# A change to a kernel

A Trainium2 kernel in Tile. Each change is traced through the code before it is run; then its result is given, and at the end why.

## The inputs

From the reference program:

~~~python
D_MODEL = 1024
BATCH = 1
SEQ = 4096
DEPTH = 1
DEC_BATCH = 1
DEC_SEQ = 32
PAST_LEN = 1024
CHUNK = 64
D_MIX = 2 * D_MODEL
SSD_WIDTH = D_MODEL
SSD_HEAD_DIM = 64
SSD_HEADS = SSD_WIDTH // SSD_HEAD_DIM
SSD_GROUPS = 2
SSD_STATE = 128
SSD_CONV_W = 4
SSD_CHUNK = CHUNK
CONV_DIM = SSD_WIDTH + 2 * SSD_GROUPS * SSD_STATE
GMLP_WIDTH = D_MIX - SSD_WIDTH
GMLP_GROUPS = 8
GMLP_GROUP_DIM = GMLP_WIDTH // GMLP_GROUPS
GMLP_CHUNK = 128
D_IN_PROJ = SSD_WIDTH + CONV_DIM + SSD_HEADS + 3 * GMLP_WIDTH
EPS = 1e-6
kernel_name = "hybrid_ssd_gmlp_stream_step"
_drawn_inputs = setup_inputs
def setup_inputs(seed: int = 0) -> dict:
    key = jax.random.key(seed)
    ks = jax.random.split(key, 24)
    f32 = jnp.float32
    nrm = lambda k, s: jax.random.normal(k, s, dtype=f32)
    dt0 = jnp.exp(jax.random.uniform(ks[10], (DEPTH, SSD_HEADS), dtype=f32,
                                     minval=np.log(1e-3), maxval=np.log(1e-1)))
    return {
        "x_prompt": nrm(ks[0], (BATCH, SEQ, D_MODEL)),
        "x_sample": nrm(ks[1], (DEC_BATCH, DEC_SEQ, D_MODEL)),
        "state_conv": nrm(ks[2], (DEPTH, DEC_BATCH, SSD_CONV_W - 1, CONV_DIM)),
        "state_ssm": 0.1 * nrm(ks[3], (DEPTH, DEC_BATCH, SSD_HEADS, SSD_HEAD_DIM, SSD_STATE)),
        "c_prompt": nrm(ks[4], (BATCH, D_MODEL)),
        "c_sample": nrm(ks[5], (DEC_BATCH, D_MODEL)),
        "w_ada": 0.3 * D_MODEL ** -0.5 * nrm(ks[6], (DEPTH, D_MODEL, 3 * D_MODEL)),
        "b_ada": 0.01 * nrm(ks[7], (DEPTH, 3 * D_MODEL)),
        "g_pre": 1.0 + 0.1 * nrm(ks[8], (DEPTH, D_MODEL)),
        "g_post": 1.0 + 0.1 * nrm(ks[9], (DEPTH, D_MODEL)),
        "w_in": D_MODEL ** -0.5 * nrm(ks[11], (DEPTH, D_MODEL, D_IN_PROJ)),
        "conv_w": SSD_CONV_W ** -0.5 * nrm(ks[12], (DEPTH, SSD_CONV_W, CONV_DIM)),
        "conv_b": 0.01 * nrm(ks[13], (DEPTH, CONV_DIM)),
        "dt_bias": dt0 + jnp.log(-jnp.expm1(-dt0)),
        "a_log": jnp.log(jax.random.uniform(ks[14], (DEPTH, SSD_HEADS), dtype=f32, minval=1.0, maxval=16.0)),
        "d_skip": 1.0 + 0.1 * nrm(ks[15], (DEPTH, SSD_HEADS)),
        "g_v": 1.0 + 0.1 * nrm(ks[16], (DEPTH, GMLP_WIDTH)),
        "beta_v": 0.01 * nrm(ks[17], (DEPTH, GMLP_WIDTH)),
        "w_s": GMLP_CHUNK ** -0.5 * nrm(ks[18], (DEPTH, GMLP_GROUPS, GMLP_CHUNK, GMLP_CHUNK)),
        "b_s": 1.0 + 0.1 * nrm(ks[19], (DEPTH, GMLP_GROUPS, GMLP_CHUNK)),
        "w_out": D_MIX ** -0.5 * nrm(ks[20], (DEPTH, D_MIX, D_MODEL)),
    }
def setup_inputs(seed=0):
    import zlib
    import numpy as np
    out = dict(_drawn_inputs(seed))
    spreads = {}
    factors = {'g_post': 3.05, 'conv_b': 2.952, 'd_skip': 8.0, 'beta_v': 5.798, 'b_s': 4.925}
    for name, (base, spread) in spreads.items():
        noise = np.random.default_rng([zlib.crc32(name.encode()), seed]).standard_normal(out[name].shape)
        drawn = base * np.exp(spread * noise) if base else spread * noise
        out[name] = __import__('jax').numpy.asarray(drawn.astype(out[name].dtype))
    for name, factor in factors.items():
        out[name] = (out[name] * factor).astype(out[name].dtype)
    return out
~~~

## The kernel

This version passes the check below. Parts that the changes do not touch are left out, as marked.

~~~python
import itertools
import math
from contextlib import ExitStack
import concourse.bass as bass
import concourse.tile as tile
from concourse import mybir
from concourse._compat import with_exitstack
from concourse.masks import make_identity
F32 = mybir.dt.float32
F16 = mybir.dt.float16
BF16 = mybir.dt.bfloat16
I32 = mybir.dt.int32
# ... lines 13 to 15 left out
P = 128
DM = 1024
KT = DM // P
HD = 64
NH = 16
EPS = 1e-6
B23 = float(2 ** 23)
# ... lines 23 to 30 stand in the diff
    def __init__(self, name, idx, x, y, T, Q):
        self.name, self.idx, self.x, self.y, self.T, self.Q = name, idx, x, y, T, Q
        self.nch = T // Q
@with_exitstack
def hybrid_step_kernel(ctx: ExitStack, tc: tile.TileContext, io: dict, out: list):
    nc = tc.nc
    (y_p, y_s, conv_p, ssm_p, conv_s, ssm_s, v_s_out) = out
    x_p = io["x_prompt"][0]
    x_s = io["x_sample"][0]
    w_in = io["w_in"][0]
    w_out = io["w_out"][0]
    w_ada = io["w_ada"][0]
    SEQ = x_p.shape[0]
    T = 512
    NB = SEQ // T
    SB = min(3, NB - 1)
    TS = x_s.shape[0]
    const = ctx.enter_context(tc.tile_pool(name="const", bufs=1))
    wk = ctx.enter_context(tc.tile_pool(name="wk", bufs=1))
    psp = ctx.enter_context(tc.tile_pool(name="psp", bufs=8, space=bass.MemoryType.PSUM))
    dram = ctx.enter_context(tc.tile_pool(name="dram", bufs=1, space=bass.MemoryType.DRAM))
    def psum(name="ps"):
        return psp.tile([P, 512], F32, tag="ps", name=name)
    def big(name):
        return wk.tile([P, DM], F32, tag="big", name=name, bufs=7)
    def wslot(shape, dt, name):
        return wk.tile(shape, dt, tag="w", name=name, bufs=5)
    def tmp2(st, name):
        return wk.tile([P, st.T], F32, tag="t2" + st.name, name=name, bufs=4 if st is prompt else 2)
    def small(shape, name, dt=F32, bufs=2):
        return wk.tile(shape, dt, tag="sm_" + name, name=name, bufs=bufs)
    pend = []
    clk = [0, 0]
    def later(lag, fn, *args):
        if lag == 0:
            fn(*args)
            return
        clk[1] += 1
        pend.append((clk[0] + lag, clk[1], fn, args))
# ... lines 70 to 77 left out
    def drain():
        while pend:
            tick()
    def newton(dst, t, yi, a):
        nc.vector.tensor_single_scalar(yi, t.bitcast(I32), 1, op=ALU.logical_shift_right)
        nc.vector.tensor_scalar(yi, yi, -1.0, RSQRT_MAGIC, op0=ALU.mult, op1=ALU.add)
        y = yi.bitcast(F32)
        for it in range(3):
            nc.vector.tensor_mul(a, y, y)
            nc.vector.tensor_mul(a, a, t)
            nc.vector.tensor_scalar(a, a, -0.5, 1.5, op0=ALU.mult, op1=ALU.add)
            nc.vector.tensor_mul(dst if it == 2 else y, y, a)
    def pow2_of_ssq(ss, shape, tag, s_out, inv_out=None):
        h = small(shape, tag + "_h", I32, bufs=1)
        nc.vector.tensor_scalar_max(h.bitcast(F32), ss, 2.0 ** -60)
        nc.vector.tensor_single_scalar(h, h, 24, op=ALU.logical_shift_right)
        nc.vector.tensor_scalar(s_out.bitcast(I32), h, -B23, 204.0 * B23, op0=ALU.mult, op1=ALU.add)
        if inv_out is not None:
            nc.vector.tensor_scalar(inv_out.bitcast(I32), h, B23, 50.0 * B23, op0=ALU.mult, op1=ALU.add)
    ident = const.tile([P, P], F32, name="ident")
# ... lines 98 to 103 stand in the diff
    nc.gpsimd.affine_select(tri, ones, pattern=[[1, P]], compare_op=ALU.is_ge, fill=0.0,
                            base=0, channel_multiplier=-1)
# ... lines 106 to 153 stand in the diff
        later(lag, phase_a_norm, st, ssq, then)
    def phase_a_norm(st, ssq, then):
        t = small([P, st.nch], "rs_t" + st.name)
        nc.vector.tensor_scalar(t[0:st.Q], ssq[0:st.Q], 1.0 / DM, EPS, op0=ALU.mult, op1=ALU.add)
        r = small([P, st.nch], "rs_r" + st.name)
        rs = r[0:st.Q]
        yi = small([P, st.nch], "rs_y" + st.name, I32)[0:st.Q]
        a = small([P, st.nch], "rs_a" + st.name)[0:st.Q]
        newton(rs, t[0:st.Q], yi, a)
        for c in range(st.nch):
            xt = st.nxt[c][0:st.Q]
            nc.vector.tensor_scalar(xt, xt, rs[:, c:c + 1], None, op0=ALU.mult)
        if then is not None:
            then()
    def phase_a_tail(st, lags=None):
        hT = wk.tile([P, 2, KT, st.T], F16, tag="hT" + st.name, name="hT" + st.name,
                     bufs=2 if st is prompt else 1)
        st.hN = hT
        for kt in range(KT):
            if lags is None:
                phase_a_kt(st, hT, st.nxt, kt)
# ... lines 175 to 203 stand in the diff
                                   op0=ALU.add, op1=ALU.mult)
    bnd = const.tile([P, 2, KT], F32, name="bnd")
    bnd2 = const.tile([P, 2, KT], F32, name="bnd2")
    nc.vector.tensor_scalar(bnd, gcol, math.sqrt(DM), None, op0=ALU.mult)
    nc.vector.tensor_single_scalar(bnd.bitcast(I32), bnd.bitcast(I32), 0x7FFFFFFF, op=ALU.bitwise_and)
    nc.vector.tensor_single_scalar(bnd2.bitcast(I32), scol.bitcast(I32), 0x7FFFFFFF, op=ALU.bitwise_and)
    nc.vector.tensor_tensor(bnd, bnd, bnd2, op=ALU.add)
    bmx = const.tile([P, 1], F32, name="bmx")
    nc.vector.tensor_reduce(bmx, bnd, axis=AX.XY, op=ALU.max)
    ps = psum("ps_bmx")
    nc.tensor.transpose(ps[0:1, 0:P], bmx, ident)
    bm1 = const.tile([1, 1], F32, name="bm1")
    nc.vector.tensor_reduce(bm1, ps[0:1, 0:P], axis=AX.X, op=ALU.max)
    nc.vector.tensor_scalar_max(bm1, bm1, 2.0 ** -40)
    ps = psum("ps_bm1")
    nc.tensor.matmul(ps[:, 0:1], ones[0:1, :], bm1, start=True, stop=True)
    e_i = const.tile([P, 1], I32, name="e_i")
    nc.vector.tensor_copy(e_i.bitcast(F32), ps[:, 0:1])
    nc.vector.tensor_single_scalar(e_i, e_i, 23, op=ALU.logical_shift_right)
    a_sc = const.tile([P, 1], F32, name="a_sc")
    a_inv = const.tile([P, 1], F32, name="a_inv")
    nc.vector.tensor_scalar(a_sc.bitcast(I32), e_i, -B23, (127.0 + 14 + 127) * B23, op0=ALU.mult, op1=ALU.add)
# ... lines 226 to 232 stand in the diff
    offs = ([OFF_B + i * P for i in range(2)] + [OFF_C + i * P for i in range(2)] +
            [OFF_X + i * P for i in range(8)] + [OFF_Z + i * P for i in range(8)] +
            [OFF_U + i * P for i in range(8)] + [OFF_G + i * P for i in range(8)])
    w_dram = [dram.tile([P, 2 * KT * P], F16, name=f"wd{j}", tag=f"wd{j}") for j in range(NS)]
    v_dram = [dram.tile([P, 2048], F16, name=f"vd{j}", tag=f"vd{j}") for j in range(8)]
    o_dram = [dram.tile([P, 2048], F16, name=f"od{j}", tag=f"od{j}") for j in range(16)]
    w_in_v = w_in.rearrange("(kt p) n -> p kt n", p=P)
    def ssq_total(cols_ap, n, tag):
        ps = psum("ps_ssq")
        for i in range(n):
            nc.tensor.matmul(ps[:, 0:1], ones, cols_ap[:, i:i + 1], start=(i == 0), stop=(i == n - 1))
        return ps[:, 0:1]
    def split_w(dst_hi, dst_lo, wf, s):
        nc.scalar.activation(dst_hi, wf, AF.Identity, scale=s)
        nc.vector.scalar_tensor_tensor(dst_lo, wf, s, dst_hi, op0=ALU.mult, op1=ALU.subtract)
    def wtile(j, first):
        wt = wslot([P, 2, KT, P], F16, "wt")
        if not first:
            nc.sync.dma_start(out=wt.rearrange("p a k c -> p (a k c)"), in_=w_dram[j])
            return wt
        wf = wslot([P, KT, P], F32, "wf")
        nc.sync.dma_start(out=wf, in_=w_in_v[:, :, offs[j]:offs[j] + P])
        ss = small([P, 1], "wss")
        nc.scalar.activation(wt[:, 0].bitcast(BF16), wf, AF.Square, accum_out=ss)
        s = small([P, 1], "wsc")
        pow2_of_ssq(ssq_total(ss, 1, "w"), [P, 1], "wp", s, scw[:, j:j + 1])
        nc.vector.tensor_scalar(scw[:, j:j + 1], scw[:, j:j + 1], a_inv, None, op0=ALU.mult)
        split_w(wt[:, 0], wt[:, 1], wf, s)
        nc.gpsimd.dma_start(out=w_dram[j], in_=wt.rearrange("p a k c -> p (a k c)"))
        return wt
    wdt = const.tile([P, KT, 2 * NH], F16, name="wdt")
    sc_dt = const.tile([P, 1], F32, name="sc_dt")
    wdf = big("wdf")[:, 0:KT * NH].rearrange("p (k h) -> p k h", h=NH)
    nc.sync.dma_start(out=wdf, in_=w_in_v[:, :, OFF_DT:OFF_DT + NH])
    ss = small([P, 1], "wss")
    wdj = tmp2(prompt, "junk").bitcast(BF16)[:, 0:KT * NH]
    nc.scalar.activation(wdj, wdf.rearrange("p k h -> p (k h)"), AF.Square, accum_out=ss)
    s = small([P, 1], "wsc")
# ... lines 271 to 287 stand in the diff
            nc.sync.dma_start(out=wt.rearrange("p a k c -> p (a k c)"), in_=d[idx])
            return wt
        wf = wslot([P, 2, 512], F32, "wf")
        nc.sync.dma_start(out=wf, in_=src)
# ... lines 292 to 299 stand in the diff
            n = 0
            for kt in range(KT):
                for a, b in ((0, 0), (0, 1), (1, 0)):
                    nc.tensor.matmul(ps[:, 0:st.T], wt[:, a, kt, :], st.h[:, b, kt, :],
                                     start=(n == 0), stop=(n == 3 * KT - 1))
                    n += 1
            res.append(ps[:, 0:st.T])
        return res
    def conv(st, ps, ct, j, dst):
        Ts = st.T
        xp = wk.tile([P, Ts + 3], F32, tag="xp" + st.name, name="xp", bufs=2)
        nc.vector.tensor_copy(xp[:, 0:3], st.halo[:, :, ct])
        nc.scalar.activation(xp[:, 3:Ts + 3], ps, AF.Identity, scale=scw[:, j:j + 1])
        nc.vector.tensor_copy(st.halo[:, :, ct], xp[:, Ts:Ts + 3])
        def w(k):
            return cols[:, R_CW + k * 12 + ct:R_CW + k * 12 + ct + 1]
        nc.vector.tensor_scalar(dst, xp[:, 0:Ts], w(0), cols[:, R_CB + ct:R_CB + ct + 1],
                                op0=ALU.mult, op1=ALU.add)
        for k in range(1, 4):
            nc.vector.scalar_tensor_tensor(dst, xp[:, k:k + Ts], w(k), dst, op0=ALU.mult, op1=ALU.add)
        nc.scalar.activation(dst, dst, AF.Silu)
    def dt_stage(st):
        Q, n = st.Q, st.nch
        nm = st.name
        ps = psum("ps_dt")
# ... lines 325 to 349 left out
        st.dt = t3("dt", bufs=2)
        nc.vector.scalar_tensor_tensor(st.dt, p, 2.0, t, op0=ALU.mult, op1=ALU.add)
# ... lines 352 to 354 left out
        Q, n, nm = st.Q, st.nch, st.name
        def t3(name, dt=F32, bufs=1):
            return small([P, n, NH], name + nm, dt, bufs)[0:Q]
        ps = psum("ps_ac")
# ... lines 359 to 361 left out
        st.ac = t3("ac", bufs=2)
        nc.vector.tensor_copy(st.ac.rearrange("q c h -> q (c h)"), ps[0:Q, 0:n * NH])
        st.dc = small([P, n, NH], "dc" + nm)
        nc.scalar.activation(st.dc.rearrange("q c h -> q (c h)"), ps[:, 256:256 + n * NH], AF.Exp)
        st.de = t3("de", bufs=2)
# ... lines 367 to 376 left out
        Q, n, nm = st.Q, st.nch, st.name
        ps = psum("ps_a3").bitcast(BF16)
        for c in range(n):
            nc.tensor.transpose(ps[0:48, c * Q:(c + 1) * Q], a3[:, c, :], identb[0:Q, 0:Q])
        st.acT = small([48, st.T], "acT" + nm, BF16)
        nc.vector.tensor_copy(st.acT, ps[0:48, 0:st.T])
    def b_stage(st, g, ps):
# ... lines 384 to 386 left out
        conv(st, ps, 8 + g, T_B + g, bT)
        st.bT.append(bT)
    def c_stage(st, g, ps):
        cT = wk.tile([P, st.T], F32, tag="cT" + st.name, name="cT", bufs=2)
        conv(st, ps, 10 + g, T_C + g, cT)
        st.cT.append(cT)
        later(1, bc_stage, st, g)
    def bc_stage(st, g):
        Q, n, Ts, nm = st.Q, st.nch, st.T, st.name
        bT, cT = st.bT[g], st.cT[g]
        ps = psum("ps_bt")
        for c in range(n):
            nc.tensor.transpose(ps[0:Q, c * P:(c + 1) * P], bT[:, c * Q:(c + 1) * Q], ident)
        bt = wk.tile([P, n, P], F32, tag="bt" + nm, name="bt", bufs=2)
        nc.scalar.activation(bt[0:Q].rearrange("q c m -> q (c m)"), ps[0:Q, 0:n * P], AF.Copy)
        st.bt.append(bt)
        ps = psum("ps_cb")
        for c in range(n):
            sl = slice(c * Q, (c + 1) * Q)
            nc.tensor.matmul(ps[0:Q, sl], bT[:, sl], cT[:, sl], start=True, stop=True)
        cb = wk.tile([P, n, Q], F32, tag="cb" + nm, name="cb", bufs=2)
# ... lines 408 to 414 stand in the diff
        for half in range(2):
# ... lines 416 to 423 stand in the diff
                        for i, (a, b) in enumerate(((0, 0), (0, 1), (1, 0))):
                            for c in range(st.nch):
                                nc.tensor.matmul(ps[st][c][0:st.Q], st.h[:, a, kt, c * st.Q:(c + 1) * st.Q],
                                                 wt[:, kk, b, :], start=(kt == 0 and i == 0),
                                                 stop=(kt == KT - 1 and i == 2))
                if k2 < KT // 2 - 1:
                    tick()
            for st in active:
                for c in range(st.nch):
                    nc.scalar.activation(st.v[c][0:st.Q, half * 512:half * 512 + 512], ps[st][c][0:st.Q],
                                         AF.Identity, scale=sc_v[0:st.Q])
            tick()
        for st in active:
            Q, n = st.Q, st.nch
            mv = small([P, n, 2], "mv" + st.name)
            for c in range(n):
                bn = small([P, 2, 6], "bn" + st.name)
                for half in range(2):
                    nc.vector.bn_stats(bn[0:Q, half, :], st.v[c][0:Q, half * 512:half * 512 + 512])
                nc.vector.bn_aggr(mv[0:Q, c, :], bn[0:Q])
            t = small([P, n], "vt" + st.name)[0:Q]
            r = small([P, n], "vr" + st.name)[0:Q]
            yi = small([P, n], "vy" + st.name, I32)[0:Q]
            a = small([P, n], "va" + st.name)[0:Q]
            nc.vector.tensor_scalar(t, mv[0:Q, :, 1], EPS, None, op0=ALU.add)
            newton(r, t, yi, a)
            for c in range(n):
                nc.vector.tensor_scalar(st.v[c][0:Q], st.v[c][0:Q], mv[0:Q, c, 0:1], r[:, c:c + 1],
                                        op0=ALU.subtract, op1=ALU.mult)
    def new_mix(st):
        return wk.tile([P, st.T], F32, tag="mix" + st.name, name="mix", bufs=18 if st is prompt else 16)
# ... lines 455 to 462 left out
        st.mix[k] = m
# ... lines 464 to 473 left out
        nc.scalar.activation(w.zs, ps_z, AF.Silu, scale=scw[:, T_Z + j:T_Z + j + 1])
    def pair_xt(st, j, w):
        Q, n, Ts, nm = st.Q, st.nch, st.T, st.name
        g = j // 4
        ps = psum("ps_xt")
# ... lines 479 to 483 left out
        for dst, src, f, eng in ((w.xdt, ps[0:Q, 0:n * P].rearrange("q (c m) -> q c m", c=n), st.dt, nc.vector),
                                 (w.xde, w.xdt, st.de, nc.gpsimd)):
# ... lines 486 to 503 left out
    def pair_state(st, j, w):
# ... lines 505 to 510 left out
        H = st.H[:, j * P:(j + 1) * P]
        w.hc = wk.tile([P, n, P], F32, tag="hc" + nm, name="hc", bufs=1)
        nc.vector.tensor_copy(w.hc[:, 0, :], H)
        for c in range(n):
            nh = w.hc[:, c + 1, :] if c < n - 1 else H
            for hh in range(2):
                hsl = slice(hh * HD, (hh + 1) * HD)
# ... lines 518 to 522 left out
    def pair_y(st, j, w):
        Q, n, Ts = st.Q, st.nch, st.T
# ... lines 525 to 542 left out
        nc.scalar.activation(m, ps_g, AF.Silu, scale=scw[:, T_G + g:T_G + g + 1])
        return m
    def group_u(st, g, ps_u, m):
        Q, n, Ts, nm = st.Q, st.nch, st.T, st.name
        nc.vector.scalar_tensor_tensor(m, ps_u, scw[:, T_U + g:T_U + g + 1], m, op0=ALU.mult, op1=ALU.mult)
        ps = psum("ps_sp")
# ... lines 549 to 559 left out
    def finalize_mix(st):
        Ts, nm, Q, n = st.T, st.name, st.Q, st.nch
        ps = psum("ps_ms")
        nc.tensor.matmul(ps[:, 0:Ts], ones, st.acc, start=True, stop=True)
        sb = tmp2(st, "sb")
        nc.vector.tensor_scalar_max(sb, ps[:, 0:Ts], 2.0 ** -60)
        sbi = sb.bitcast(I32)
        nc.vector.tensor_single_scalar(sbi, sbi, 24, op=ALU.logical_shift_right)
        nc.vector.tensor_scalar(sbi, sbi, -B23, 204.0 * B23, op0=ALU.mult, op1=ALU.add)
        later(2, mix_eps, st, sb)
        st.msplit = []
        for i in range(16):
            later(i // 2, mix_split, st, i, st.mix[i], sb)
    def mix_split(st, i, m, sb):
        t = tmp2(st, "ms")
        nc.vector.tensor_tensor(t, m, sb, op=ALU.mult)
        sp = m.bitcast(F16).rearrange("p (a t) -> p a t", a=2)
        nc.scalar.activation(sp[:, 0, :], t, AF.Copy)
        eng = nc.gpsimd if i % 2 else nc.vector
        eng.tensor_tensor(sp[:, 1, :], t, sp[:, 0, :], op=ALU.subtract)
        st.msplit.append(sp)
    def mix_eps(st, sb):
        Q, n, nm = st.Q, st.nch, st.name
        ps = psum("ps_c")
# ... lines 584 to 590 stand in the diff
        for st in active:
            st.o = [big("o") for _ in range(st.nch)]
            st.os = small([P, st.nch, 2], "os" + st.name)
        ps = {}
        for half in range(2):
# ... lines 596 to 603 stand in the diff
                        for i, (a, b) in enumerate(((0, 0), (0, 1), (1, 0))):
                            for c in range(st.nch):
                                nc.tensor.matmul(ps[st][c][0:st.Q], st.msplit[kt][:, a, c * st.Q:(c + 1) * st.Q],
                                                 wt[:, kk, b, :], start=(kt == 0 and i == 0),
                                                 stop=(kt == 15 and i == 2))
                if k2 < 7:
                    yield
            for st in active:
                for c in range(st.nch):
                    osl = st.o[c][0:st.Q, half * 512:half * 512 + 512]
                    nc.scalar.activation(osl, ps[st][c][0:st.Q], AF.Square,
                                         accum_out=st.os[0:st.Q, c, half:half + 1])
                    nc.scalar.activation(osl, ps[st][c][0:st.Q], AF.Copy)
            if half == 0:
                yield
        for st in active:
            Q, n, nm = st.Q, st.nch, st.name
            if st is sample:
                st.gp = big("gp_s")
                nc.sync.dma_start(out=st.gp[0:TS], in_=gp_dram[1:2, :].to_broadcast([TS, DM]))
# ... lines 624 to 637 left out
    def finish(st, conv_out, ssm_out):
        hk = small([P, 36], "hk")
        nc.vector.tensor_copy(hk, st.halo.rearrange("p k c -> p (k c)"))
        ps = psum("ps_f")
        nc.tensor.transpose(ps[0:36, 0:P], hk, ident)
        hr = small([36, P], "hr", bufs=1)
        nc.vector.tensor_copy(hr, ps[0:36, 0:P])
        nc.gpsimd.dma_start(out=conv_out.rearrange("k (c p) -> (k c) p", p=P), in_=hr)
        so = big("so")
        for hb in range(2):
            ps = psum("ps_f")
            for i in range(4):
                j = hb * 4 + i
                nc.tensor.transpose(ps[:, i * P:(i + 1) * P], st.H[:, j * P:(j + 1) * P], ident)
            nc.vector.tensor_copy(so[:, hb * 512:(hb + 1) * 512], ps)
        nc.gpsimd.dma_start(out=ssm_out.rearrange("(j h) p n -> (h p) j n", h=2),
                            in_=so.rearrange("q (j n) -> q j n", n=P))
    prompt.H = const.tile([P, DM], F32, name="Hp")
    nc.gpsimd.memset(prompt.H, 0.0)
    prompt.halo = const.tile([P, 3, 12], F32, name="halo_p")
    nc.gpsimd.memset(prompt.halo, 0.0)
    gp_dram = dram.tile([2, DM], F32, name="gp_dram")
# ... lines 660 to 696 stand in the diff
        phase_a_tail(st)
        st.halo = const.tile([P, 3, 12], F32, name="halo_s")
        hr = small([36, P], "hr", bufs=1)
        nc.sync.dma_start(out=hr, in_=io["state_conv"][0, 0].rearrange("k (c p) -> (k c) p", p=P))
        ps = psum("ps_h")
        nc.tensor.transpose(ps[:, 0:36], hr, ident[0:36, 0:36])
        nc.vector.tensor_copy(st.halo.rearrange("p k c -> p (k c)"), ps[:, 0:36])
        st.H = big("Hs")
        so = big("so")
        nc.sync.dma_start(out=so.rearrange("q (j n) -> q j n", n=P),
                          in_=io["state_ssm"][0, 0].rearrange("(j h) p n -> (h p) j n", h=2))
        for hb in range(2):
            ps = psum("ps_h")
            for i in range(4):
                j = hb * 4 + i
                nc.tensor.transpose(ps[:, i * P:(i + 1) * P], so[:, j * P:(j + 1) * P], ident)
            nc.vector.tensor_copy(st.H[:, hb * 512:(hb + 1) * 512], ps)
    def v_output():
        gv, bv = wslot([P, DM], F32, "gv"), wslot([P, DM], F32, "bv")
        nc.sync.dma_start(out=gv[0:TS], in_=io["g_v"].to_broadcast([TS, DM]))
        nc.sync.dma_start(out=bv[0:TS], in_=io["beta_v"].to_broadcast([TS, DM]))
# ... lines 718 to 724 stand in the diff
    for b in range(NB):
        first = b == 0
        active = [prompt]
        prompt.h = prompt.hN
        if b == SB:
            sample.h = sample.hN
            active.append(sample)
        if b + 1 < NB:
            phase_a_load(prompt, (b + 1) * T, 7 if b else 3, lambda: phase_a_tail(prompt, [1 + k for k in range(KT)]))
        for st in active:
            dt_stage(st)
        outs = out_proj(prev, b == 1) if prev is not None else iter(())
# ... lines 737 to 748 stand in the diff
            if i in (1, 2):
# ... lines 750 to 761 stand in the diff
            st.mix = {}
# ... lines 763 to 775 stand in the diff
        if b == SB:
# ... lines 777 to 788 stand in the diff
    seq, dec = shapes["x_prompt"][1], shapes["x_sample"][1]
    return [(1, seq, DM), (1, dec, DM), (1, 1, 3, 1536), (1, 1, NH, HD, P), (1, 1, 3, 1536),
            (1, 1, NH, HD, P), (1, 1, dec, DM)]
def kernel(**inputs):
    import numpy as _np
    import concourse.bacc as _bacc
    from concourse.bass_utils import run_bass_kernel_spmd as _run
    nc = _bacc.Bacc("TRN2", target_bir_lowering=False, num_devices=1)
    arrays, io, outs = {}, {}, []
    for name in _INS:
        a = _np.ascontiguousarray(inputs[name])
        arrays[f"in_{name}_dram"] = a
        io[name] = nc.dram_tensor(f"in_{name}_dram", a.shape, mybir.dt.from_np(a.dtype), kind="ExternalInput").ap()
    shapes = _outs({k: inputs[k].shape for k in _INS})
    for i, shape in enumerate(shapes):
        outs.append(nc.dram_tensor(f"out_{i}_dram", shape, F32, kind="ExternalOutput").ap())
    with tile.TileContext(nc) as tc:
        hybrid_step_kernel(tc, io, outs)
    r = _run(nc, [arrays], core_ids=[0])
    return tuple(r.results[0][f"out_{i}_dram"] for i in range(len(shapes)))
~~~

## The check

Each version is built for the chip and then run in the instruction-level simulator with its race detector on. The run must end, and the outputs must be finite and agree with the reference within bounds. A version can fail by a data race, a semaphore race, a deadlock, NaN or inf, wrong values, a read of memory that it has not written, or a refusal by the build. The simulator fills memory that was never written with NaN and refuses most reads of bytes that still belong to an earlier tile. Tile gives a tile its slot at its first write; tiles of one tag take their slots in the order in which the code first writes them, while other ready work may be reordered; a deadlock over slots is found when the kernel is built. The race detector takes semaphore waits and drains, with what follows from them, as order. Queue order serves between TensorE's matmuls and transposes, except in the row-tile case below; on another engine it does not order a compute instruction's write after an earlier compute instruction's read, whatever the distance. It also counts as data races, when nothing orders them, two engines on one PSUM bank and 32-partition quadrant, reads included; two matmuls from different row tiles of one tiling mode into one bank and quadrant; and two Pool instructions in which different Q7 cores both read or both write the same 16 partitions, the cores being counted from each operand's start partition. A wait on an engine's compute instruction covers its earlier compute instructions. Most reads of SBUF or PSUM bytes last written under another tensor's name are refused, padding included.

## Change 1, to the kernel above

~~~diff
--- before.py
+++ after.py
@@ -23,8 +23,7 @@
 RSQRT_MAGIC = float(0x5F3759DF)
 OFF_Z, OFF_X, OFF_B, OFF_C, OFF_DT = 0, 1024, 2048, 2304, 2560
 OFF_U, OFF_V, OFF_G = 2576, 3600, 4624
-R_SH, R_SC, R_GP, R_CW, R_CB, R_BV, R_GV, R_D, R_C = 0, 8, 16, 24, 72, 84, 92, 100, 108
-R_N = 124
+R_SH, R_SC, R_GP, R_CW, R_CB, R_BV, R_GV, R_D = 0, 8, 16, 24, 72, 84, 92, 100
 class Work:
     pass
 class Stream:
@@ -98,6 +97,14 @@
     make_identity(nc, ident)
     identb = const.tile([P, P], BF16, name="identb")
     nc.vector.tensor_copy(identb, ident)
+    ld = nc.sync.dma_start
+    crow = small([16, P], "crow", bufs=1)
+    ld(out=crow[0:8], in_=io["c_prompt"][0].rearrange("(r c) -> r c", c=P))
+    ld(out=crow[8:16], in_=io["c_sample"][0].rearrange("(r c) -> r c", c=P))
+    ps = psum("ps_rows")
+    nc.tensor.transpose(ps[:, 0:16], crow, ident[0:16, 0:16])
+    sc_c = const.tile([P, KT, 2], F32, name="sc_c")
+    nc.scalar.activation(sc_c.rearrange("p k s -> p s k"), ps[:, 0:16].rearrange("p (s k) -> p s k", s=2), AF.Silu)
     ones = const.tile([P, P], F32, name="ones")
     nc.vector.memset(ones, 1.0)
     tri = const.tile([P, P], F32, name="tri")
@@ -106,48 +113,17 @@
     selc = const.tile([48, NH], BF16, name="selc")
     nc.vector.tensor_tensor(selc, ident[0:48, 0:16], ident[0:48, 16:32], op=ALU.add)
     nc.vector.tensor_tensor(selc, selc, ident[0:48, 32:48], op=ALU.add)
-    rows = big("rows")[:, 0:P]
-    nc.vector.memset(rows, 0.0)
-    b_ada = io["b_ada"][0].rearrange("(r c) -> r c", c=P)
-    ld = nc.sync.dma_start
-    ld(out=rows[R_C:R_C + 8], in_=io["c_prompt"][0].rearrange("(r c) -> r c", c=P))
-    ld(out=rows[R_C + 8:R_C + 16], in_=io["c_sample"][0].rearrange("(r c) -> r c", c=P))
-    ld(out=rows[R_SH:R_SH + 16], in_=b_ada[0:16])
-    ld(out=rows[R_GP:R_GP + 8], in_=io["g_pre"][0].rearrange("(r c) -> r c", c=P))
-    ld(out=rows[R_CW:R_CW + 48], in_=io["conv_w"][0].rearrange("k (r c) -> (k r) c", c=P))
-    ld(out=rows[R_CB:R_CB + 12], in_=io["conv_b"][0].rearrange("(r c) -> r c", c=P))
-    ld(out=rows[R_BV:R_BV + 8], in_=io["beta_v"][0].rearrange("(r c) -> r c", c=P))
-    ld(out=rows[R_GV:R_GV + 8], in_=io["g_v"][0].rearrange("(r c) -> r c", c=P))
-    dsk = small([NH // 2, 2], "dsk", bufs=1)
-    ld(out=dsk, in_=io["d_skip"][0].rearrange("(j h) -> j h", h=2))
-    drow = small([NH // 2, P], "drow", bufs=1)
-    nc.vector.tensor_copy(drow.rearrange("j (h p) -> j h p", h=2),
-                          dsk.unsqueeze(2).to_broadcast([NH // 2, 2, HD]))
-    ld(out=rows[R_D:R_D + 8], in_=drow)
-    ps = psum("ps_rows")
-    nc.tensor.transpose(ps[:, 0:P], rows, ident)
-    cols = const.tile([P, P], F32, name="cols")
-    nc.vector.tensor_copy(cols, ps[:, 0:P])
-    dtb = const.tile([P, NH], F32, name="dtb")
-    ld(out=dtb, in_=io["dt_bias"].to_broadcast([P, NH]))
-    a_bc = const.tile([P, NH], F32, name="a_bc")
-    ld(out=a_bc, in_=io["a_log"].to_broadcast([P, NH]))
-    nc.scalar.activation(a_bc, a_bc, AF.Exp)
-    nc.vector.tensor_scalar_mul(a_bc, a_bc, -1.0)
-    sc_c = const.tile([P, KT, 2], F32, name="sc_c")
-    nc.scalar.activation(sc_c.rearrange("p k s -> p s k"),
-                         cols[:, R_C:R_C + 16].rearrange("p (s k) -> p s k", s=2), AF.Silu)
     prompt = Stream("p", 0, x_p, y_p[0], T, P)
     sample = Stream("s", 1, x_s, y_s[0], TS, TS)
-    def load_x(st, r0, n, name):
+    def load_x(st, r0, n, name, queue=nc.sync):
         t = big(name)
-        nc.sync.dma_start(out=t[0:n], in_=st.x[r0:r0 + n, :])
+        queue.dma_start(out=t[0:n], in_=st.x[r0:r0 + n, :])
         return t
-    def phase_a_load(st, t0, lag=0, then=None):
+    def phase_a_load(st, t0, lag=0, then=None, queue=nc.sync):
         st.nxt = []
         ssq = small([P, st.nch], "ssq" + st.name)
         for c in range(st.nch):
-            xt = load_x(st, t0 + c * st.Q, st.Q, "xa")
+            xt = load_x(st, t0 + c * st.Q, st.Q, "xa", queue)
             junk = tmp2(prompt, "junk").bitcast(BF16)
             nc.scalar.activation(junk[0:st.Q], xt[0:st.Q], AF.Square, accum_out=ssq[0:st.Q, c:c + 1])
             st.nxt.append(xt)
@@ -175,29 +151,71 @@
             else:
                 later(lags[kt], phase_a_kt, st, hT, st.nxt, kt)
     def phase_a_kt(st, hT, nxt, kt):
-        Q, Ts = st.Q, st.T
+        phase_a_split(st, hT, phase_a_transpose(st, nxt, kt), kt)
+    def phase_a_transpose(st, nxt, kt):
+        Q = st.Q
         ps = psum("ps_xT")
         for c in range(st.nch):
             nc.tensor.transpose(ps[:, c * Q:(c + 1) * Q], nxt[c][0:Q, kt * P:(kt + 1) * P], ident[0:Q, 0:Q])
+        return ps
+    def phase_a_split(st, hT, ps, kt):
         full = tmp2(st, "full")
-        nc.vector.tensor_scalar(full, ps[:, 0:Ts], gcol[:, st.idx, kt:kt + 1],
+        nc.vector.tensor_scalar(full, ps[:, 0:st.T], gcol[:, st.idx, kt:kt + 1],
                                 scol[:, st.idx, kt:kt + 1], op0=ALU.mult, op1=ALU.add)
         nc.scalar.activation(hT[:, 0, kt, :], full, AF.Copy)
         nc.gpsimd.tensor_tensor(hT[:, 1, kt, :], full, hT[:, 0, kt, :], op=ALU.subtract)
-    phase_a_load(prompt, 0)
-    def mod_cols(part, ps):
-        for kt in range(KT):
-            wa = wslot([P, DM], F32, "wa")
-            nc.sync.dma_start(out=wa, in_=w_ada[kt * P:(kt + 1) * P, part * DM:(part + 1) * DM])
-            for ct in range(KT):
-                nc.tensor.matmul(ps[:, ct * 2:ct * 2 + 2], wa[:, ct * P:(ct + 1) * P], sc_c[:, kt, :],
-                                 start=(kt == 0 and ct == 0), stop=(kt == KT - 1 and ct == KT - 1))
+    def mod_rows(part, kts, pg, wget):
+        for kt in kts:
+            wa = wget(kt)
+            for half in range(2):
+                nc.tensor.matmul(pg[half][0:2], sc_c[:, kt, :], wa[:, half * 512:(half + 1) * 512],
+                                 start=(kt == 0), stop=(kt == KT - 1))
+    def load_wa(part, kt):
+        wa = wslot([P, DM], F32, "wa")
+        nc.sync.dma_start(out=wa, in_=w_ada[kt * P:(kt + 1) * P, part * DM:(part + 1) * DM])
+        return wa
+    phase_a_load(prompt, 0, queue=nc.gpsimd)
+    ps_x0 = [phase_a_transpose(prompt, prompt.nxt, kt) for kt in range(3)]
+    mrow = [big("mrow") for _ in range(2)]
+    for part in range(2):
+        pg = [psum("ps_mod") for _ in range(2)]
+        mod_rows(part, range(KT), pg, lambda kt: load_wa(part, kt))
+        for half in range(2):
+            nc.vector.tensor_copy(mrow[part][0:2, half * 512:(half + 1) * 512], pg[half][0:2])
+    rows = big("rows")[:, 0:P]
+    nc.vector.memset(rows, 0.0)
+    b_ada = io["b_ada"][0].rearrange("(r c) -> r c", c=P)
+    ld(out=rows[R_SH:R_SH + 16], in_=b_ada[0:16])
+    ld(out=rows[R_GP:R_GP + 8], in_=io["g_pre"][0].rearrange("(r c) -> r c", c=P))
+    ld(out=rows[R_CW:R_CW + 48], in_=io["conv_w"][0].rearrange("k (r c) -> (k r) c", c=P))
+    ld(out=rows[R_CB:R_CB + 12], in_=io["conv_b"][0].rearrange("(r c) -> r c", c=P))
+    ld(out=rows[R_BV:R_BV + 8], in_=io["beta_v"][0].rearrange("(r c) -> r c", c=P))
+    ld(out=rows[R_GV:R_GV + 8], in_=io["g_v"][0].rearrange("(r c) -> r c", c=P))
+    dsk = small([NH // 2, 2], "dsk", bufs=1)
+    ld(out=dsk, in_=io["d_skip"][0].rearrange("(j h) -> j h", h=2))
+    drow = small([NH // 2, P], "drow", bufs=1)
+    nc.vector.tensor_copy(drow.rearrange("j (h p) -> j h p", h=2),
+                          dsk.unsqueeze(2).to_broadcast([NH // 2, 2, HD]))
+    ld(out=rows[R_D:R_D + 8], in_=drow)
+    ps = psum("ps_rows")
+    nc.tensor.transpose(ps[:, 0:P], rows, ident)
+    cols = const.tile([P, P], F32, name="cols")
+    nc.vector.tensor_copy(cols, ps[:, 0:P])
+    dtb = const.tile([P, NH], F32, name="dtb")
+    ld(out=dtb, in_=io["dt_bias"].to_broadcast([P, NH]))
+    a_bc = const.tile([P, NH], F32, name="a_bc")
+    ld(out=a_bc, in_=io["a_log"].to_broadcast([P, NH]))
+    nc.scalar.activation(a_bc, a_bc, AF.Exp)
+    nc.vector.tensor_scalar_mul(a_bc, a_bc, -1.0)
     gcol = const.tile([P, 2, KT], F32, name="gcol")
     scol = const.tile([P, 2, KT], F32, name="scol")
+    ps = psum("ps_modT")
+    for part in range(2):
+        for ct in range(KT):
+            c0 = part * 2 * KT + ct * 2
+            nc.tensor.transpose(ps[:, c0:c0 + 2], mrow[part][0:2, ct * P:(ct + 1) * P], ident[0:2, 0:2])
     for part, dst, row in ((0, scol, R_SH), (1, gcol, R_SC)):
-        ps = psum("ps_mod")
-        mod_cols(part, ps)
-        nc.vector.tensor_tensor(dst, ps[:, 0:2 * KT].rearrange("p (c s) -> p s c", s=2),
+        nc.vector.tensor_tensor(dst, ps[:, part * 2 * KT:(part + 1) * 2 * KT].rearrange("p (c s) -> p s c", s=2),
                                 cols[:, row:row + KT].unsqueeze(1).to_broadcast([P, 2, KT]), op=ALU.add)
     nc.vector.scalar_tensor_tensor(gcol, gcol, 1.0,
                                    cols[:, R_GP:R_GP + KT].unsqueeze(1).to_broadcast([P, 2, KT]),
@@ -226,7 +244,10 @@
     nc.vector.tensor_scalar(a_inv.bitcast(I32), e_i, B23, -14.0 * B23, op0=ALU.mult, op1=ALU.add)
     nc.vector.tensor_scalar(gcol, gcol, a_sc, None, op0=ALU.mult)
     nc.vector.tensor_scalar(scol, scol, a_sc, None, op0=ALU.mult)
-    phase_a_tail(prompt)
+    prompt.hN = wk.tile([P, 2, KT, T], F16, tag="hTp", name="hTp", bufs=2)
+    for kt in range(KT):
+        ps = ps_x0[kt] if kt < 3 else phase_a_transpose(prompt, prompt.nxt, kt)
+        phase_a_split(prompt, prompt.hN, ps, kt)
     NS = 36
     scw = const.tile([P, NS], F32, name="scw")
     T_B, T_C, T_X, T_Z, T_U, T_G = 0, 2, 4, 12, 20, 28
@@ -271,17 +292,22 @@
     pow2_of_ssq(ssq_total(ss, 1, "d"), [P, 1], "wp", s, sc_dt)
     nc.vector.tensor_scalar(sc_dt, sc_dt, a_inv, None, op0=ALU.mult)
     split_w(wdt[:, :, 0:NH], wdt[:, :, NH:2 * NH], wdf, s)
-    def global_scale(src, n, name):
-        ss = const.tile([P, n], F32, name=name + "_ss")
-        for i in range(n):
+    class Scale:
+        def __init__(self, src, n, name):
+            self.src, self.n, self.name = src, n, name
+            self.ss = const.tile([P, n], F32, name=name + "_ss")
+            self.s = const.tile([P, 1], F32, name=name + "_s")
+            self.inv = const.tile([P, 1], F32, name=name + "_i")
+        def load(self, i):
             wf = wslot([P, DM], F32, "wf")
-            nc.sync.dma_start(out=wf, in_=src(i))
-            junk = tmp2(prompt, "junk").bitcast(BF16)
-            nc.scalar.activation(junk, wf, AF.Square, accum_out=ss[:, i:i + 1])
-        s = const.tile([P, 1], F32, name=name + "_s")
-        inv = const.tile([P, 1], F32, name=name + "_i")
-        pow2_of_ssq(ssq_total(ss, n, name), [P, 1], "wp", s, inv)
-        return s, inv
+            nc.sync.dma_start(out=wf, in_=self.src[i * P:(i + 1) * P, :])
+            nc.scalar.activation(tmp2(prompt, "junk").bitcast(BF16), wf, AF.Square, accum_out=self.ss[:, i:i + 1])
+        def total(self):
+            pow2_of_ssq(ssq_total(self.ss, self.n, self.name), [P, 1], "wp", self.s, self.inv)
+    vscale = Scale(w_in[:, OFF_V:OFF_V + DM], KT, "gv")
+    oscale = Scale(w_out, 16, "go")
+    sc_v = const.tile([P, 1], F32, name="sc_v")
+    w_out_v = w_out.rearrange("(kt p) n -> p kt n", p=P)
     def mtile(d, idx, src, s, first):
         wt = wslot([P, 2, 2, 512], F16, "wm")
         if not first:
@@ -292,8 +318,41 @@
         split_w(wt[:, :, 0], wt[:, :, 1], wf, s)
         nc.gpsimd.dma_start(out=d[idx], in_=wt.rearrange("p a k c -> p (a k c)"))
         return wt
-    def proj(j, active, first):
-        wt = wtile(j, first)
+    def v_tile(half, k2, first):
+        c0 = OFF_V + half * 512
+        return mtile(v_dram, half * 4 + k2, w_in_v[:, 2 * k2:2 * k2 + 2, c0:c0 + 512], vscale.s, first)
+    def o_tile(half, k2, first):
+        return mtile(o_dram, half * 8 + k2, w_out_v[:, 2 * k2:2 * k2 + 2, half * 512:half * 512 + 512],
+                     oscale.s, first)
+    AHEAD = 3
+    PG_ORDER = [("p", 0)] + [t for k in range(7) for t in (("p", k + 1), ("g", k))] + [("g", 7)]
+    order, ready = [], []
+    def plan():
+        def out(first, k):
+            if first and k < KT:
+                order.append((load_wa, (2, k)))
+            order.append((o_tile, (k // 8, k % 8, first)))
+        for b in range(NB):
+            first = b == 0
+            for i, j in enumerate((T_B, T_C, T_B + 1, T_C + 1)):
+                order.append((wtile, (j, first)))
+                if b > 0:
+                    for k in ((), (0, 1), (2, 3), range(4, 16))[i]:
+                        out(b == 1, k)
+            for k in range(8):
+                order.append((v_tile, (k // 4, k % 4, first)))
+            for kind, i in PG_ORDER:
+                for j in ((T_X + i, T_Z + i) if kind == "p" else (T_G + i, T_U + i)):
+                    order.append((wtile, (j, first)))
+        for k in range(16):
+            out(NB == 1, k)
+    def wget():
+        while order and len(ready) <= AHEAD:
+            fn, args = order.pop(0)
+            ready.append(fn(*args))
+        return ready.pop(0)
+    def proj(active):
+        wt = wget()
         res = []
         for st in active:
             ps = psum("ps_proj")
@@ -408,7 +467,7 @@
         nc.vector.tensor_tensor(cb[0:Q], ps[0:Q, 0:Ts].rearrange("q (c l) -> q c l", l=Q),
                                 tri[0:Q, 0:Q].unsqueeze(1).to_broadcast([Q, n, Q]), op=ALU.mult)
         st.cb.append(cb)
-    def v_stage(active, first):
+    def v_stage(active):
         ps = {}
         for st in active:
             st.v = [big("v") for _ in range(st.nch)]
@@ -416,8 +475,7 @@
             for st in active:
                 ps[st] = [psum("ps_v") for _ in range(st.nch)]
             for k2 in range(KT // 2):
-                src = w_in_v[:, 2 * k2:2 * k2 + 2, OFF_V + half * 512:OFF_V + half * 512 + 512]
-                wt = mtile(v_dram, half * 4 + k2, src, s_v, first)
+                wt = wget()
                 for kk in range(2):
                     kt = 2 * k2 + kk
                     for st in active:
@@ -584,7 +642,7 @@
         for c in range(n):
             nc.tensor.matmul(ps[0:Q, c:c + 1], sb[0:1, c * Q:(c + 1) * Q], ones[0:1, 0:1], start=True, stop=True)
         st.c2 = small([P, n], "c2" + nm)[0:Q]
-        nc.vector.tensor_scalar(st.c2, ps[0:Q, 0:n], s_o[0:Q], None, op0=ALU.mult)
+        nc.vector.tensor_scalar(st.c2, ps[0:Q, 0:n], oscale.s[0:Q], None, op0=ALU.mult)
         nc.vector.tensor_mul(st.c2, st.c2, st.c2)
         nc.vector.tensor_scalar(st.c2, st.c2, EPS, None, op0=ALU.mult)
     def out_proj(active, first):
@@ -596,8 +654,9 @@
             for st in active:
                 ps[st] = [psum("ps_out") for _ in range(st.nch)]
             for k2 in range(8):
-                src = w_out.rearrange("(kt p) n -> p kt n", p=P)[:, 2 * k2:2 * k2 + 2, half * 512:half * 512 + 512]
-                wt = mtile(o_dram, half * 8 + k2, src, s_o, first)
+                if first and half == 0:
+                    gate_step(k2)
+                wt = wget()
                 for kk in range(2):
                     kt = 2 * k2 + kk
                     for st in active:
@@ -660,37 +719,42 @@
     gp_p = const.tile([P, DM], F32, name="gp_p")
     wsT = const.tile([P, KT, P], F32, name="wsT")
     r_sp = const.tile([P, KT, P], F32, name="r_sp")
-    def late_constants():
+    gate_ps = []
+    def gate_step(kt):
+        if kt == 0:
+            gate_ps.extend(psum("ps_gate") for _ in range(2))
+        mod_rows(2, [kt], gate_ps, lambda _: wget())
+        if kt < KT - 1:
+            return
         gr = wslot([P, DM], F32, "gr")
         ba = wslot([P, DM], F32, "ba")
         gpo = wslot([P, DM], F32, "gpo")
         nc.sync.dma_start(out=ba[0:2], in_=io["b_ada"][:, 2 * DM:3 * DM].to_broadcast([2, DM]))
         nc.sync.dma_start(out=gpo[0:2], in_=io["g_post"].to_broadcast([2, DM]))
-        pg = [psum("ps_gate") for _ in range(2)]
-        for kt in range(KT):
-            wa = wslot([P, DM], F32, "wa")
-            nc.sync.dma_start(out=wa, in_=w_ada[kt * P:(kt + 1) * P, 2 * DM:3 * DM])
-            for half in range(2):
-                nc.tensor.matmul(pg[half][0:2], sc_c[:, kt, :], wa[:, half * 512:(half + 1) * 512],
-                                 start=(kt == 0), stop=(kt == KT - 1))
         for half in range(2):
             hsl = slice(half * 512, (half + 1) * 512)
-            nc.vector.tensor_tensor(gr[0:2, hsl], pg[half][0:2], ba[0:2, hsl], op=ALU.add)
+            nc.vector.tensor_tensor(gr[0:2, hsl], gate_ps[half][0:2], ba[0:2, hsl], op=ALU.add)
         nc.vector.tensor_mul(gr[0:2], gr[0:2], gpo[0:2])
         nc.gpsimd.dma_start(out=gp_dram, in_=gr[0:2])
-        nc.sync.dma_start(out=gp_p, in_=gp_dram[0:1, :].to_broadcast([P, DM]))
+        nc.gpsimd.dma_start(out=gp_p, in_=gp_dram[0:1, :].to_broadcast([P, DM]))
         prompt.gp = gp_p
-        ws = wslot([P, KT, P], F32, "ws")
-        nc.sync.dma_start(out=ws, in_=io["w_s"][0].rearrange("g t s -> t g s"))
-        bs = wslot([P, DM], F32, "bs")
-        nc.sync.dma_start(out=bs, in_=io["b_s"].rearrange("o g t -> o (g t)").to_broadcast([P, DM]))
-        for g in range(KT):
+    def spatial_weights():
+        ws = big("ws").rearrange("p (g s) -> p g s", s=P)
+        nc.gpsimd.dma_start(out=ws, in_=io["w_s"][0].rearrange("g t s -> t g s"))
+        bs = big("bs")
+        nc.gpsimd.dma_start(out=bs, in_=io["b_s"].rearrange("o g t -> o (g t)").to_broadcast([P, DM]))
+        later(3, spatial_products, ws, bs)
+    def spatial_products(ws, bs):
+        for g0 in range(0, KT, 2):
             ps = psum("ps_ws")
-            nc.tensor.transpose(ps[:, 0:P], ws[:, g, :], ident)
-            nc.vector.tensor_tensor(wsT[:, g, :], ps[:, 0:P], tri, op=ALU.mult)
-            nc.tensor.matmul(ps[:, P:2 * P], ones, wsT[:, g, :], start=True, stop=True)
-            nc.vector.scalar_tensor_tensor(r_sp[:, g, :], ps[:, P:2 * P], cols[:, R_BV + g:R_BV + g + 1],
-                                           bs[:, g * P:(g + 1) * P], op0=ALU.mult, op1=ALU.add)
+            for g in (g0, g0 + 1):
+                c0 = (g - g0) * 2 * P
+                nc.tensor.transpose(ps[:, c0:c0 + P], ws[:, g, :], ident)
+                nc.vector.tensor_tensor(wsT[:, g, :], ps[:, c0:c0 + P], tri, op=ALU.mult)
+                nc.tensor.matmul(ps[:, c0 + P:c0 + 2 * P], ones, wsT[:, g, :], start=True, stop=True)
+                nc.vector.scalar_tensor_tensor(r_sp[:, g, :], ps[:, c0 + P:c0 + 2 * P],
+                                               cols[:, R_BV + g:R_BV + g + 1], bs[:, g * P:(g + 1) * P],
+                                               op0=ALU.mult, op1=ALU.add)
     def start_sample():
         st = sample
         phase_a_load(st, 0)
@@ -718,7 +782,7 @@
         nc.vector.tensor_mul(gv[0:TS], gv[0:TS], sample.v[0][0:TS])
         nc.vector.tensor_tensor(gv[0:TS], gv[0:TS], bv[0:TS], op=ALU.add)
         nc.gpsimd.dma_start(out=v_s_out[0, 0], in_=gv[0:TS])
-    s_v = sc_v = s_o = None
+    plan()
     prev = None
     if SB == 0:
         start_sample()
@@ -737,12 +801,17 @@
         def out_steps(n):
             for _ in itertools.islice(outs, n):
                 tick()
-        for i, (off, g, fn) in enumerate(((T_B, 0, b_stage), (T_C, 0, c_stage),
-                                          (T_B, 1, b_stage), (T_C, 1, c_stage))):
-            res = proj(off + g, active, first)
+        for i, (g, fn) in enumerate(((0, b_stage), (0, c_stage), (1, b_stage), (1, c_stage))):
+            res = proj(active)
             for si, st in enumerate(active):
                 fn(st, g, res[si])
+            if first and i == 0:
+                for k in range(KT):
+                    vscale.load(k)
             tick()
+            if first and i == 1:
+                vscale.total()
+                nc.vector.tensor_mul(sc_v, vscale.inv, a_inv)
             if i == 0 and prev is not None:
                 for st in prev:
                     finalize_mix(st)
@@ -750,12 +819,8 @@
                 out_steps(2)
         out_steps(16)
         if first:
-            s_v, inv = global_scale(lambda i: w_in[i * P:(i + 1) * P, OFF_V:OFF_V + DM], KT, "gv")
-            sc_v = const.tile([P, 1], F32, name="sc_v")
-            nc.vector.tensor_mul(sc_v, inv, a_inv)
-        v_stage(active, first)
-        if first:
-            late_constants()
+            spatial_weights()
+        v_stage(active)
         if b == SB:
             v_output()
         for st in active:
@@ -763,13 +828,15 @@
             st.t0o = b * T if st is prompt else 0
         if b + 1 == SB:
             later(22, start_sample)
-        for kind, i in [("p", 0)] + [t for k in range(7) for t in (("p", k + 1), ("g", k))] + [("g", 7)]:
-            if first and (kind, i) == ("p", 7):
-                s_o, _ = global_scale(lambda i: w_out[i * P:(i + 1) * P, :], 16, "go")
-            res = proj((T_X if kind == "p" else T_G) + i, active, first)
+        if first:
+            for k in range(16):
+                later(k + 1, oscale.load, k)
+            later(19, oscale.total)
+        for kind, i in PG_ORDER:
+            res = proj(active)
             ws = [(pair_x if kind == "p" else group_g)(st, i, res[si]) for si, st in enumerate(active)]
             tick()
-            res = proj((T_Z if kind == "p" else T_U) + i, active, first)
+            res = proj(active)
             for si, st in enumerate(active):
                 (pair_z if kind == "p" else group_u)(st, i, res[si], ws[si])
             tick()
@@ -777,12 +844,12 @@
             finish(sample, conv_s[0, 0], ssm_s[0, 0])
         prev = active
     drain()
+    finish(prompt, conv_p[0, 0], ssm_p[0, 0])
     for st in prev:
         finalize_mix(st)
     tick()
     for _ in out_proj(prev, NB == 1):
         tick()
-    finish(prompt, conv_p[0, 0], ssm_p[0, 0])
 _INS = ["x_prompt", "x_sample", "state_conv", "state_ssm", "c_prompt", "c_sample", "w_ada", "b_ada", "g_pre",
         "g_post", "w_in", "conv_w", "conv_b", "dt_bias", "a_log", "d_skip", "g_v", "beta_v", "w_s", "b_s", "w_out"]
 def _outs(shapes):
~~~

### Trace

1. Hunks in order.
- Constants: `R_C`, `R_N` dropped.
- `crow` [16,128] loaded and transposed into a "ps" bank; `sc_c` comes from Silu on PSUM.
- The `rows`/`cols` block moves later; `load_x` gains `queue`.
- `phase_a_kt` is split; `mod_rows`, `load_wa`, `ps_x0` (3 held banks), `mrow` (2 "big" tiles) and `ps_modT` are new.
- The first `hTp` is built inline.
- `Scale` class, `v_tile`, `o_tile`.
- `plan`/`wget` prefetch on tag "w" (`bufs=5`), `AHEAD = 3`.
- `v_stage`, `out_proj`, `proj` take `wget()`.
- `gate_step` replaces the gate part of `late_constants`, with `gr`, `ba`, `gpo` on "w"; `ws`, `bs` move to "big"; two groups share one `ps_ws` bank.
- Main loop: `vscale.load`, deferred `oscale.load`, `finish(prompt)` moved earlier.

2. Prologue, "big" (`bufs=7`). First writes: four `xa`, `mrow[0]`, `mrow[1]`, `rows`: 7. `wdf` waits for `rows` or `mrow`, which are read out before it. The count fits.

3. Prologue PSUM (8 banks). `ps_x0` holds 3 until the splits; `pg` takes 2 per part; `ps_rows`, `ps_modT`, `ps_bmx`, `ps_bm1` are released by readers that do not need `ps_x0`. `mrow[part][0:2]` is written over both halves before the transposes read `[0:2, ct*P:(ct+1)*P]`. `c0` runs 0..30, so columns 0:32 are written; the reads are 0:16 and 16:32. Column `c0+s` carries stream s, matching `"p (c s) -> p s c"`. `sc_c` reads `ps[:, 0:16]`, rows 0..7 prompt and 8..15 sample, the former order.

4. Does `plan` match the consumers? Block 0: 4 wtiles, 8 `v_tile`, 32 wtiles; consumed likewise. Block 1: B0, C0, `la0,o0,la1,o1`, B1, `la2,o2,la3,o3`, C1, then `la4,o4 … la7,o7,o8 … o15`. The consumer runs `out_steps(2)` after i=1 and i=2, then `out_steps(16)`; each k2 of half 0 calls `gate_step` (one `wget`) and then `wget`. The sequences agree, and `T_X+i,T_Z+i` / `T_G+i,T_U+i` match the stage order.

5. Are scales written before prefetched readers? `wget` fills `ready` to 4 and pops one, leaving 3. In block 0, i=0 traces B0,C0,B1,C1; i=1 traces v0, whose `split_w` reads `vscale.s`.
The i=1 iteration begins with `res = proj(active)`, which calls `wget`. `ready` holds 3 (C0,B1,C1); `len(ready) <= AHEAD` is true, so `order.pop(0)` yields `(v_tile, (0, 0, True))` and it is traced at once.
`vscale.total()` stands at the end of that iteration: `if first and i == 1: vscale.total()`, after `tick()`.
So `mtile(v_dram, 0, …, vscale.s, True)` runs `split_w(wt[:, :, 0], wt[:, :, 1], wf, s)` with `scale=s` on `vscale.s` in trace order before `pow2_of_ssq` writes it.

6. Recount of the first call. `ready` is empty; the loop appends at lengths 0, 1, 2, 3 and stops at 4: B0, C0, B1, C1. Pop gives B0, 3 remain. Second call: length 3 ≤ 3, append item five. Block 0's order has no `out` entries (`if b > 0`), so item five is v0. The count of step 5 stands. At that point only `vscale.load(0..7)` has been traced, writing `self.ss`; `self.s` (`gv_s`) has no writer yet. Dependencies follow trace order, so the read precedes the write and the later write must wait for it. The tile gets its slot at its first write, so this activation names a tile with no written bytes. Either the builder refuses the read of a tile never written, or the simulator meets unwritten memory in the `scale` operand, as a refused read or NaN into `wt`. The Trainium skill does not say which the builder does. The fault occurs on every schedule.

7. Could slots stop the build earlier? Tag "w", i=0: each first wtile uses `wf` (DMA first) and `wt`. After four: wt B0, C0, B1, C1 live; each `wf` is released after `split_w`. At C1: three wt, `wf`, new wt = 5, which fits. B0 is released after its matmuls. `vscale.load` needs one slot beside C0,B1,C1: fine. At i=1, v0 takes `wf` and `wt` beside C0,B1,C1 = 5. In steady state, first block: 3 ready + `wf` + `wt` = 5, the previously popped tile having been consumed by earlier-traced matmuls. `oscale.load` in ticks: 3 ready + 1. No cycle here.

8. `gate_step(7)` on "w". After its `wget`: la7 popped, `ready` = o7,o8,o9. la7 frees once its two matmuls run. `ba` and `gpo` are written by DMA, then `gr` by the add. Live: o7,o8,o9,ba,gpo = 5 once la7 is gone; `gr` needs a sixth. `ba` frees only after both adds into `gr`; `gpo` after the multiply on `gr`. o7 frees after its matmuls, which are traced later but depend only on `msplit` and `ps_out`, not on `gr`. The `wget` that pops o7 traces o10, which waits behind `gr`, yet o7's matmuls do not need o10. Ready work may be reordered, so o7 releases a slot to `gr`. The cycle does not close.

9. PSUM in block 1's out projection: four `ps_out` + two `gate_ps` = 6 held, leaving 2 for `ps_proj`, `ps_ssq`, `ps_bt`, `ps_cb`, all short-lived. With SB = 3, `prev` at b=1 is prompt only. Half 1's four banks come after half 0's are read. `prompt.gp` is set at k2=7 of half 0, before the tail reads it.

10. `oscale.s`. The first `o_tile` of block 1 is item 3 after B0,C0; it is traced about one `wget` before block 0 ends or at block 1's start. `later(19, oscale.total)` fires at tick 19 of 32, well before. `mix_eps` reads it later still. la0 is traced three items early and needs only `w_ada`.

11. DRAM copies. `w_dram[j]`, `v_dram`, `o_dram` are re-read a block after their store in trace order, so the tracker orders them. `gp_dram` store then load are both traced on gpsimd with a RAW edge on the tile.

12. `spatial_products`. One bank holds transposes at columns 0, 256 and matmuls at 128, 384, each `start=True, stop=True`, nothing accumulating; same-bank engine pairs within one tile are serialized by Tile. "big" in block 0: 4 `xa` + `ws` + `bs` = 6, then four `v`; `xa` and `ws`/`bs` free through the ticks inside `v_stage`, which come before the evacuations into `v`. `sc_v` is written at i=1, before `v_stage`.

13. Weighing. The certain fault is step 5: v0's `split_w` reads `vscale.s` before any instruction writes it. The slot counts in steps 8 and 12 are tight but close. The read names a tile with no writer yet, so the forecast is a read of unwritten memory; a build refusal or NaN in `v` are the alternative forms of the same fault.

Verdict before the run: it reads memory that it has not written, or goes out of bounds (chance of passing: 4 in 100).

### Result

The version read memory that it had not written, or went out of bounds.

~~~text
RuntimeError: Attempt to read data for sbuf tensor gv_s_423 (id: 77) accessed memory that's uninitialized
~~~

## Trying a fix

Steps 5 and 6 found it: tile gv_s of the message (gv_s_423, id 77) is vscale.s, read by split_w of item five, v0, during the i=1 call of wget; its writer, vscale.total(), is traced only after that call. Moving the total to the end of i=0 supplies the missing order.

~~~diff
--- before.py
+++ after.py
@@ -810,5 +810,5 @@
                     vscale.load(k)
             tick()
-            if first and i == 1:
+            if first and i == 0:
                 vscale.total()
                 nc.vector.tensor_mul(sc_v, vscale.inv, a_inv)
~~~

All eight vscale.load calls are traced in i=0, so the total then has every column of ss, and v0 is traced one proj later with vscale.s written. The total adds one short-lived bank; v0 still meets three ready tiles plus wf and wt, five slots. For oscale, tick 19 of 32 precedes o0, traced in block 1. The remaining risk is a hidden slot deadlock: gate_step(7) names gr as a sixth tile of tag w, and big is tight around v. Chance of passing: 77 in 100.

The patched version passed the check.

The run confirms that the total, placed at the end of i = 0, precedes v0's read, and that the tight slot counts on tags "w" and "big" build. It does not test placement before that iteration's `tick()`, and the patched version was not run on a chip. The patch cures the fault and keeps the look-ahead at `AHEAD = 3`; it gives up only one iteration of delay for the total. The forecast's "tick 19 of 32" rests on the left-out `tick`.

## Why change 1 failed

The rule comes from the code: `wget` traces a weight tile when it fills `ready`, not when the tile is consumed, so a scale must be written earlier in trace order. The earlier kernel computed `s_v` in `global_scale` before `v_stage` called `mtile` inline, which kept that order.

By the code a chip would be harmed too (not run): v0 is scaled by stale bytes, stored in `v_dram[0]` and reloaded in later blocks.

The trace in hindsight. Steps 5 and 6 decided it; the message settles step 6's doubt as a refused read in the simulator.

Step 9 lists `ps_ssq` among block 1's banks, but in the printed code `ssq_total` runs only in the prologue, in `wtile` with `first` true and in `Scale.total`, none of which is traced in block 1; the list also omits the `ps_xT` banks of the deferred `phase_a_kt` calls.

Step 10: "is item 3 after B0,C0" is false; `load_wa(2, 0)` is item 3 of block 1, the first `o_tile` item 4.

Step 12: `xa` freed by ticks "before the evacuations into `v`" is likely false: the last `phase_a_kt` fires at tick 3 + 8 = 11, while half 0's evacuations follow tick 7.

The tick counts of steps 10 and 12 rest on the left-out `tick`; steps 6, 8 and 11 on assumed builder behaviour. No second fault showed: the patched version builds with step 8's depth of 3 and step 12's tiles unchanged.

To carry over. When tile preparation moves into a look-ahead queue, run the fill loop by hand for the first calls and check that every value which a prefetched item reads, a scale included, is written earlier in trace order than the instruction of that item that reads it.
